# A change to a kernel

A Trainium2 kernel in raw Bass. Each change is traced through the code before it is run; then its result is given, and at the end why.

## The inputs

From the reference program:

~~~python
D_MODEL = 1024
BATCH = 1
SEQ = 512
DEPTH = 1
DEC_BATCH = 1
DEC_SEQ = 32
PAST_LEN = 128
CHUNK = 64
Q_BLOCK = 128
H_A = 8
DH_A = 64
WA = H_A * DH_A
H_B = 8
DK_B = 64
DV_B = 128
QK_B = H_B * DK_B
V_B = H_B * DV_B
CONV_W = 4
CONV_DIM = 2 * QK_B + V_B
N_GROUPS = 4
EXPERTS_PER_GROUP = 8
N_EXPERTS = N_GROUPS * EXPERTS_PER_GROUP
TOP_K = 2
D_EXPERT = 512
MOE_BLOCK = 128
EPS = 1e-6
IN_SPLITS = (WA, WA, WA, H_A, QK_B, QK_B, V_B, H_B, H_B, V_B, D_MODEL, D_MODEL)
D_IN = 3 * WA + H_A + 2 * QK_B + V_B + 2 * H_B + V_B + 2 * D_MODEL
kernel_name = "fox_gdn_hier_moe_streaming_step"
_drawn_inputs = setup_inputs
def setup_inputs(seed: int = 0) -> dict:
    key = jax.random.key(seed)
    ks = jax.random.split(key, 32)
    f32 = jnp.float32
    L = DEPTH
    def nrm(k, shape, scale):
        return jax.random.normal(k, shape, f32) * scale
    def gain(k, shape):
        return 1.0 + 0.05 * jax.random.normal(k, shape, f32)
    dt = jnp.exp(jax.random.uniform(ks[13], (L, H_B), f32, math.log(0.001), math.log(0.1)))
    return {
        "x_prompt": nrm(ks[0], (BATCH, SEQ, D_MODEL), 1.0),
        "x_sample": nrm(ks[1], (DEC_BATCH, DEC_SEQ, D_MODEL), 1.0),
        "cache_fox_k": nrm(ks[2], (L, DEC_BATCH, PAST_LEN, H_A, DH_A), 1.0),
        "cache_fox_v": nrm(ks[3], (L, DEC_BATCH, PAST_LEN, H_A, DH_A), 1.0),
        "cache_fox_logf": jax.nn.log_sigmoid(1.0 + jax.random.normal(ks[4], (L, DEC_BATCH, PAST_LEN, H_A), f32)),
        "state_gdn": nrm(ks[5], (L, DEC_BATCH, H_B, DK_B, DV_B), 0.1),
        "state_gdn_conv": nrm(ks[6], (L, DEC_BATCH, CONV_W - 1, CONV_DIM), 1.0),
        "g_mix": gain(ks[7], (L, D_MODEL)),
        "w_in": nrm(ks[8], (L, D_MODEL, D_IN), D_MODEL ** -0.5),
        "b_f": 1.0 + 0.1 * jax.random.normal(ks[9], (L, H_A), f32),
        "g_qnorm": gain(ks[10], (L, DH_A)),
        "g_knorm": gain(ks[11], (L, DH_A)),
        "w_conv": nrm(ks[12], (L, CONV_W, CONV_DIM), CONV_W ** -0.5),
        "a_log": jnp.log(jax.random.uniform(ks[14], (L, H_B), f32, 1.0, 16.0)),
        "dt_bias": dt + jnp.log(-jnp.expm1(-dt)),
        "g_onorm": gain(ks[15], (L, DV_B)),
        "b_gate": nrm(ks[16], (L, 2 * D_MODEL), 0.1),
        "w_br_a": nrm(ks[17], (L, WA, D_MODEL), WA ** -0.5),
        "w_br_b": nrm(ks[18], (L, V_B, D_MODEL), V_B ** -0.5),
        "w_out": nrm(ks[19], (L, D_MODEL, D_MODEL), D_MODEL ** -0.5),
        "g_ffn": gain(ks[20], (L, D_MODEL)),
        "w_grp": nrm(ks[21], (L, D_MODEL, N_GROUPS), D_MODEL ** -0.5),
        "b_grp": nrm(ks[22], (L, N_GROUPS), 0.01),
        "w_exp": nrm(ks[23], (L, D_MODEL, N_EXPERTS), D_MODEL ** -0.5),
        "b_exp": nrm(ks[24], (L, N_EXPERTS), 0.01),
        "w_e1": nrm(ks[25], (L, N_EXPERTS, D_MODEL, D_EXPERT), D_MODEL ** -0.5),
        "w_e3": nrm(ks[26], (L, N_EXPERTS, D_MODEL, D_EXPERT), D_MODEL ** -0.5),
        "w_e2": nrm(ks[27], (L, N_EXPERTS, D_EXPERT, D_MODEL), D_EXPERT ** -0.5),
    }
def setup_inputs(seed=0):
    import zlib
    import numpy as np
    out = dict(_drawn_inputs(seed))
    spreads = {}
    factors = {'b_grp': 2.777, 'b_exp': 4.275}
    for name, (base, spread) in spreads.items():
        noise = np.random.default_rng([zlib.crc32(name.encode()), seed]).standard_normal(out[name].shape)
        drawn = base * np.exp(spread * noise) if base else spread * noise
        out[name] = __import__('jax').numpy.asarray(drawn.astype(out[name].dtype))
    for name, factor in factors.items():
        out[name] = (out[name] * factor).astype(out[name].dtype)
    return out
~~~

## The kernel

This version passes the check below. Parts that the changes do not touch are left out, as marked.

~~~python
from contextlib import ExitStack
import concourse.bass as bass
from concourse import mybir
DT = mybir.dt
F32, F32R, I32, U32 = DT.float32, DT.float32r, DT.int32, DT.uint32
ALU = mybir.AluOpType
ACT = mybir.ActivationFunctionType
AX = mybir.AxisListType
D = 1024
KD = D // 128
NS, NP = 32, 512
NT = NS + NP
# ... lines 13 to 15 left out
DV = 128
PAST = 128
WA = H * DH
CONV_CH = 2 * H * DH + H * DV
CONV_W = 4
# ... lines 21 to 26 stand in the diff
EPS = 1e-6
RAWS, OPS = 3, 3
# ... lines 29 to 45 left out
class Marks:
    def __init__(self, sem, names):
        self.sem, self.at, self.made = sem, {n: i + 1 for i, n in enumerate(names)}, 0
# ... lines 49 to 52 left out
    def wait(self, eng, name):
        eng.wait_ge(self.sem, self.at[name])
class Chain:
    def __init__(self, eng, sem, start=0):
        self.eng, self.sem, self.n = eng, sem, start
# ... lines 58 to 61 left out
class Kernel:
# ... lines 63 to 65 left out
        self.live, self.at = [], {}
    def sb(self, name, shape, dt=F32, ctx=None, high=False):
        size = 4
        for n in shape[1:]:
            size *= n
        size = -(-size // 32) * 32
        low, top = -(-self.nc.sbuf_base // 32) * 32, self.nc.sbuf_top // 32 * 32
        at = top - size if high else low
        for a, b in sorted(self.live, reverse=high):
            if (at >= b) if high else (at + size <= a):
                break
            at = min(at, a - size) if high else max(at, b)
        assert low <= at <= top - size, (name, size, sorted(self.live))
        span = (at, at + size)
        self.live.append(span)
        (ctx or self.top).callback(self.live.remove, span)
        self.at[name] = at
        return self.nc.alloc_sbuf_tensor_at(name, shape, dt, offset=at)
    def over(self, name, shape, dt, of, skip=0):
        return self.nc.alloc_sbuf_tensor_at(name, shape, dt, offset=self.at[of] + skip)
    def sem(self, name, ctx=None):
        s = self.nc.alloc_semaphore(name=name)
        if ctx is None:
            self.stage_sems.append(s)
        return s
# ... lines 91 to 98 left out
    def chain(self, eng, which):
        c = self.chains.get(which)
        if c is None:
            c = self.chains[which] = Chain(eng, self.sem("own_" + which, self.top))
        c.eng = eng
        return c
def build(nc, ins, outs):
    k = Kernel(nc, ins, outs)
    k.chains = {}
    with k.top:
        for which in ("vector", "scalar"):
            k.chain(None, which)
        k.gathered = [k.sem(f"b_gathered{s}", k.top) for s in range(RING)]
        k.got = [k.sem(f"y_got{m}", k.top) for m in range(10)]
        k.late = k.sem("late_stores", k.top)
        k.bank = [k.top.enter_context(nc.psum_tensor(f"bank{b}", [128, 512], F32)) for b in range(8)]
        k.table = nc.dram_tensor("token_rows", [NT, D], F32).ap()
# ... lines 116 to 123 left out
        with ExitStack() as mixer:
            k.mixer = mixer
            k.ident, k.ones, k.striu = (k.sb(name, [128, 128]) for name in ("ident", "ones", "striu"))
# ... lines 127 to 131 left out
            with ExitStack() as k.stream_ctx:
# ... lines 133 to 137 left out
                late = {}
# ... lines 139 to 159 left out
                k.sb("late", [128, 2 * KD * NT + 2 * KD * 512], F32, tail)
# ... lines 161 to 170 left out
def start(k):
# ... lines 172 to 192 left out
    xn = k.sb("nt_xn", [128, 2, D], F32, k.stage)
# ... lines 194 to 198 left out
    gain, zeroed = k.sem("nt_gain"), k.sem("nt_zeroed")
# ... lines 200 to 204 left out
    with nc.Block() as block:
        @block.vector
        def _(v):
# ... lines 208 to 210 left out
            nc.vector.memset(k.striu[:], 1.0).then_inc(early, 1)
# ... lines 212 to 231 left out
            v.wait_ge(gain, 16)
# ... lines 233 to 244 left out
        def _(g):
            g.wait_ge(early, 1)
            g.affine_select(out=k.ident[:], in_=k.ident[:], compare_op=ALU.not_equal, fill=1.0, base=0,
                            pattern=[[1, 128]], channel_multiplier=-1).then_inc(ints, 1)
            g.affine_select(out=k.striu[:], in_=k.striu[:], compare_op=ALU.is_gt, fill=0.0, base=0,
                            pattern=[[1, 128]], channel_multiplier=-1).then_inc(ints, 1)
            g.memset(k.first_stream.raw[:, 0], 0.0).then_inc(zeroed, 1)
            g.wait_ge(filled, 1)
            g.affine_select(out=k.triu[:], in_=k.triu[:], compare_op=ALU.is_ge, fill=0.0, base=0,
                            pattern=[[1, 512]], channel_multiplier=-1).then_inc(done, 1)
            g.affine_select(out=k.later_neg[:], in_=k.later_neg[:], compare_op=ALU.is_ge, fill=NEG, base=0,
                            pattern=[[1, 128]], channel_multiplier=-1).then_inc(done, 1)
            g.affine_select(out=k.causal_neg[:], in_=k.causal_neg[:], compare_op=ALU.is_ge, fill=NEG, base=0,
                            pattern=[[-1, 128]], channel_multiplier=1).then_inc(done, 1)
            pairs = k.selpair[:].rearrange("r p (a m) -> r p a m", a=2)
            for n, base in enumerate((0, -32)):
                if n == 1:
                    g.wait_ge(done, 5)
                g.affine_select(out=k.sel[:], in_=k.sel[:], compare_op=ALU.not_equal, fill=1.0, base=base,
                                pattern=[[-1, 8], [0, 128]], channel_multiplier=1).then_inc(done, 1)
                g.affine_select(out=pairs, in_=pairs, compare_op=ALU.not_equal, fill=1.0, base=base,
                                pattern=[[-2, 4], [-1, 2], [0, 64]], channel_multiplier=1).then_inc(done, 1)
# ... lines 267 to 270 left out
        def _(sp):
            for t, (c0, n) in enumerate(TILES):
                src = i["x_sample"][0] if t == 0 else i["x_prompt"][0, 128 * (t - 1):128 * t, :]
                sp.dma_start(x[0:n, t, :], src).then_inc(x_loaded[t], 16)
                if t == 0:
                    sp.dma_start(g_mix[:], i["g_mix"].broadcast_to([128, D])).then_inc(gain, 16)
# ... lines 277 to 281 left out
            with nc.allow_non_contiguous_dma(reason="small parameters"):
# ... lines 283 to 295 left out
                for dst, src in loads:
                    sp.dma_start(dst, src).then_inc(k.small_in, 16)
                k.small_loads = 16 * len(loads)
        @block.scalar
        def _(a):
            c = k.chain(a, "scalar")
            a.wait_ge(early, 1)
            def squares(t):
# ... lines 304 to 306 left out
                nc.scalar.activation(rt[0:n, t:t + 1], stat[0:n, 0, t:t + 1], ACT.Sqrt, bias=k.eps[0:n, :],
                                     scale=1.0 / D).then_inc(rms, 1)
# ... lines 309 to 341 left out
    ctx = k.mixer
# ... lines 343 to 350 left out
    def __init__(self, k, name, chunks, ctx, emptier=None, sems=None, bank=None, behind=None):
# ... lines 352 to 356 left out
        self.hi = k.sem(name + "_hi", sems)
        self.lo = k.sem(name + "_lo", sems)
        self.half = k.sem(name + "_half", sems)
        self.bank = bank or (lambda c, h: k.bank[2 * (c % 2) + h])
# ... lines 361 to 366 left out
        before = sum(1 for j in range(c) if self.emptier[j] == self.emptier[c])
# ... lines 368 to 419 left out
        self.parts, at = {}, 0
# ... lines 421 to 433 left out
    ctx = k.conv_ctx
# ... lines 435 to 447 left out
        logged, rows, turned, copied = (k.sem("sm_" + n) for n in ("logged", "rows", "turned", "copied"))
# ... lines 449 to 580 left out
        T, c = self.items[j][0:2]
# ... lines 582 to 628 left out
    R, A, P4 = range(5), range(2), range(4)
# ... lines 630 to 632 left out
    tiles = lambda r: [0] * 4 if r == 0 else [1, 2, 3, 4]
# ... lines 634 to 645 left out
        sb = lambda name, shape, dt=F32: k.sb("g_" + name, shape, dt, ctx)
# ... lines 647 to 652 left out
        S, Sg = sb("states", [128, 2, 4, DV]), sb("state_grown", [128, 4, DV])
# ... lines 654 to 672 left out
        sem = lambda name: k.sem("g_" + name)
# ... lines 674 to 696 left out
        last_turned, last_kept = sem("last_turned"), sem("last_kept")
        staged = [sem(f"staged{s}") for s in A]
        B = k.bank[2:8]
        V, Ub, O, J = B[0:2], B[2], B[3:5], B[5]
        before, after = lambda t: S[:, (t + 1) % 2], lambda t: S[:, t % 2]
# ... lines 702 to 1126 left out
                def keep(name):
                    for c, h in fill.halves(name):
                        f, i = slice(h * HALF, (h + 1) * HALF), c - c0_ - 8
                        s.wait_ge(s_.half, 2 * c + h + 1)
                        if i >= 2 and h == 0:
                            s.wait_ge(staged[i % 2], 16 * (i // 2))
                        dst = k.fT[:, c - c0_, f] if i < 0 else stage[:, i % 2, f]
                        act(dst, s_.bank(c, h)[:, 0:HALF], ACT.Copy if i < 4 else ACT.Silu).then_inc(s_.emptied_of(c), 1)
                        s_.ahead(s, c, h)
                        if h == 1 and i >= 0:
                            s_.wait_emptied(s, c, 1)
                            s.dma_start(k.vz[i], stage[:, i % 2, :]).then_inc(staged[i % 2], 16)
# ... lines 1139 to 1325 left out
def head_rows(k):
    nc, ctx = k.nc, k.stage
    s_, fT, vt, kTs = k.first_stream, k.fT, k.vt, k.kTs
    sb = lambda name, shape: k.sb("f1_" + name, shape, F32, ctx)
# ... lines 1330 to 1338 left out
    loaded, tk, tv, kc, vc, past, pastc, rest, restc, v_out, v_in, vp_in, gate, hi = (
        k.sem("f1_" + n) for n in ("loaded", "tk", "tv", "kcopy", "vcopy", "past", "pastc", "rest", "restc", "v_out", "v_in", "vp_in",
                                   "gate", "hi"))
# ... lines 1342 to 1344 left out
    with nc.Block() as block:
# ... lines 1346 to 1459 left out
        def _(a):
# ... lines 1461 to 1463 left out
            def keep(name):
                for c, h in fill.halves(name):
                    keep_chunk(c, h)
# ... lines 1467 to 1498 left out
def fox_heads(k):
    nc, ctx = k.nc, k.stage
    s_, fT, vt, vp, kTs = k.first_stream, k.fT, k.vt, k.vp, k.kTs
    A = range(2)
# ... lines 1503 to 1512 left out
    sb = lambda name, shape, dt=F32: k.sb("f_" + name, shape, dt, ctx)
# ... lines 1514 to 1520 left out
    S, T, O, Z = k.bank[2:4], k.bank[4:6], k.bank[6], k.bank[7]
    sides = [(a, f) for a in A for f in (slice(0, SK), slice(SK, NK))]
    with nc.Block() as block:
# ... lines 1524 to 1608 left out
        def _(v):
            own = k.chain(v, "vector")
            def branch(name):
                for c, h in fill.halves(name):
                    if c in BRANCH_B:
# ... lines 1614 to 1616 left out
                        v.wait_ge(s_.half, 2 * c + h + 1)
# ... lines 1618 to 1660 left out
        def _(a):
            def keep(name):
                for c, h in fill.halves(name):
                    if c in GATE_B:
                        b = GATE_B.index(c)
                        if h == 0:
                            s_.wait_emptied(a, BRANCH_B[b - 4], 1)
                        keep_gate(k, a, c, h, k.sgb[:, b % 4, :], 8 + b)
                    s_.ahead(a, c, h)
            def spread(p, i):
# ... lines 1671 to 1674 left out
                nc.scalar.activation(ncb[:, p % 2, x, f], Z[:, 0:f.stop - f.start], ACT.Copy).then_inc(biasc, 1)
# ... lines 1676 to 1697 left out
            def high(j):
# ... lines 1699 to 1701 left out
                nc.scalar.activation(k.yah[:, p, c0:c0 + n], O[:, 0:n], ACT.Copy).then_inc(outh, 1)
# ... lines 1703 to 1715 left out
def mixed_rows(k):
    nc, ctx = k.nc, k.stage
# ... lines 1718 to 1722 left out
    with nc.Block() as block:
# ... lines 1724 to 1750 left out
        def _(a):
            for c in range(KD):
# ... lines 1753 to 1759 left out
                for h in range(2):
                    a.wait_ge(s_.half, 2 * (g + 1) + h + 1)
# ... lines 1762 to 1764 left out
                nc.scalar.activation(ms[:, 0, c, :], tmp[:, c % 2, 0:NS], ACT.Copy, scale=0.5).then_inc(high, 1)
# ... lines 1766 to 1768 left out
        def _(v):
            for c in range(KD):
# ... lines 1771 to 1774 left out
                for h in range(2):
                    f = slice(h * HALF, (h + 1) * HALF)
                    v.wait_ge(s_.half, 2 * (g + 1) + h + 1)
# ... lines 1778 to 1787 left out
class OutStream:
    def __init__(self, k, ctx):
# ... lines 1790 to 1794 left out
        self.hi, self.lo, self.used, self.x_loaded = (k.sem("o_" + n, ctx) for n in ("hi", "lo", "used", "x_loaded"))
# ... lines 1796 to 1804 left out
    def split_hi(self, a, j):
# ... lines 1806 to 1808 left out
        self.k.nc.scalar.activation(self.whi[:, j % KD, :], self.raw[:, j % KD, :], ACT.Copy).then_inc(self.hi, 1)
    def split_lo(self, g, j):
        g.wait_ge(self.hi, self.turn[j] + 1)
        self.k.nc.gpsimd.tensor_tensor(self.wlo[:, j % KD, :], self.raw[:, j % KD, :], self.whi[:, j % KD, :].bitcast(F32),
                                       ALU.subtract).then_inc(self.lo, 1)
# ... lines 1814 to 1819 left out
    def first_half(self, pe, d):
        pe.wait_ge(self.lo, self.turn[d] + 1)
# ... lines 1822 to 1824 left out
    def second_half(self, pe, bank, t, first):
        for d in range(KD):
            if first:
                pe.wait_ge(self.lo, self.turn[KD + d] + 1)
# ... lines 1829 to 1833 left out
def expert_tensors(k):
    nc, ctx = k.nc, k.experts
    sem = lambda name: k.sem(name, ctx)
    k.w1, k.w3, k.w2 = [], [], []
    k.w1_loaded, k.w3_loaded, k.w2_loaded = ([sem(f"{w}_loaded{s}") for s in range(RING)] for w in ("w1", "w3", "w2"))
    for s in range(RING - 1):
        k.w1.append(k.sb(f"e_w1_{s}", [128, KD, FE], F32, k.rings))
        k.w3.append(k.sb(f"e_w3_{s}", [128, KD, FE], F32, k.rings))
        k.w2.append(k.sb(f"e_w2_{s}", [128, FE // 128, D], F32, k.rings))
    s, size = RING - 1, 4 * KD * FE
# ... lines 1844 to 1861 stand in the diff
    k.br = k.sb("b_router", [128, NL], F32, k.routing)
def load_router(k, sp):
    with k.nc.allow_non_contiguous_dma(reason="router columns"):
        for dst, src in ((k.wr[:, :, 0:GROUPS], k.i["w_grp"][0].rearrange("(k p) n -> p k n", p=128)),
# ... lines 1866 to 1870 left out
            sp.dma_start(dst, src).then_inc(k.router_loaded, 16)
# ... lines 1872 to 1874 left out
def load_weights(k, sp, name, tiles, loaded, e, slot):
    src = expert_matrix(k, name, e).rearrange("(p k) n -> p (k n)", p=128)
    sp.dma_start(tiles[slot][:].rearrange("p k n -> p (k n)"), src).then_inc(loaded[slot], 16)
# ... lines 1878 to 1880 left out
def load_down(k, sp, e, slot):
    src = expert_matrix(k, "w_e2", e).rearrange("(a p b) n -> p a (b n)", a=2, p=128)
    sp.dma_start(k.w2[slot][:].rearrange("p (a b) n -> p a (b n)", a=2), src).then_inc(k.w2_loaded[slot], 16)
def project_and_choose(k):
    nc, ctx, o = k.nc, k.stage, k.out_stream
    V = nc.vector
# ... lines 1887 to 1893 stand in the diff
    made, padded, zeroed, based, weighed, added0, added1, squared, rms, normed, tabled, turned, moved, scored, biased, chosen, \
        counted, ranked, listed, projected, cleared, tabulated, inverted = (k.sem("c_" + n) for n in (
            "made", "padded", "zeroed", "based", "weighed", "added0", "added1", "squared", "rms", "normed", "tabled", "turned", "moved",
            "scored", "biased", "chosen", "counted", "ranked", "listed", "projected", "cleared", "tabulated", "inverted"))
    sums = both[:, 0:2, :].rearrange("p a e -> p (a e)")
    P, TA, TB, L, C, S = k.bank[0:2], k.bank[2], k.bank[3], k.bank[4:6], k.bank[6], k.bank[7]
    slot = lambda i: i % 2 if i < 4 else 2
    tiles = [(i, t, TILES[t][0], TILES[t][1]) for i, t in enumerate(ORDER)]
    with nc.Block() as block:
# ... lines 1903 to 1916 left out
            load_down(k, sp, RING - 1, RING - 1)
        @block.gpsimd
# ... lines 1919 to 1928 stand in the diff
                if i == 4:
# ... lines 1930 to 1938 stand in the diff
        def _(a):
            def move(i, n, h, bank):
# ... lines 1941 to 1952 left out
                nc.scalar.activation(junk[0:n, :], k.x[0:n, t, 0:512], ACT.Square, accum_out=s0[0:n, t:t + 1]).then_inc(squared, 1)
                a.wait_ge(squared, i + 1)
# ... lines 1955 to 1961 stand in the diff
                    a.wait_ge(projected, 5)
# ... lines 1963 to 1967 left out
                nc.scalar.activation(rt[0:n, t:t + 1], s1[0:n, t:t + 1], ACT.Sqrt, bias=s0[0:n, t:t + 1],
                                     scale=1.0 / D).then_inc(rms, 1)
# ... lines 1970 to 1979 left out
        def _(pe):
# ... lines 1981 to 2001 left out
            def count(i, n):
# ... lines 2003 to 2006 left out
                nc.tensor.matmul(C[0:n, 0:NE], k.striu[0:n, 0:n], both[0:n, slot(i), :], start=(i == 0), stop=True).then_inc(counted, 1)
            def place(i, n):
                pe.wait_ge(ranked, i + 1)
                for j in range(2):
                    at = 2 * NE * (i == 4) + NE * j
# ... lines 2012 to 2041 left out
        def _(v):
# ... lines 2043 to 2045 left out
            V.memset(k.gm[:], 0.0)
# ... lines 2047 to 2059 stand in the diff
            v.wait_ge(squared, 5)
            V.tensor_scalar(s0[:], s0[:], 1.0 / D, EPS, ALU.mult, ALU.add).then_inc(based, 1)
            def ranks(i):
# ... lines 2063 to 2065 left out
                for j in range(2):
                    V.tensor_scalar(b1[0:n, j, :], k.oh[0:n, j, t, :], k.token[0:n, t:t + 1], None, ALU.mult)
                v.wait_ge(counted, i + 1)
                for j in range(2):
                    last = V.tensor_tensor_reduce(out=(tmp, em)[j][0:n, :], in0=k.oh[0:n, j, t, :], in1=C[0:n, 0:NE], scale=1.0, scalar=0.0,
# ... lines 2071 to 2077 stand in the diff
                    c(V.tensor_scalar(em[0:n, :], r1[1][0:n, 0:NE], k.oh[0:n, 1, t, 0:1], None, ALU.mult))
                    c(V.scalar_tensor_tensor(out=k.first_oh[:, 0:NE], in0=r1[0][0:n, 0:NE], scalar=k.oh[0:n, 0, t, 0:1],
                                             in1=em[0:n, :], op0=ALU.mult, op1=ALU.add))
                    c(V.tensor_scalar(em[0:n, :], r1[1][0:n, NE:SLOTS], k.oh[0:n, 1, t, 0:1], None, ALU.mult))
                    c(V.scalar_tensor_tensor(out=k.first_oh[:, NE:SLOTS], in0=r1[0][0:n, NE:SLOTS], scalar=k.oh[0:n, 0, t, 0:1],
                                             in1=em[0:n, :], op0=ALU.mult, op1=ALU.add))
            for i, t, c0, n in tiles:
# ... lines 2085 to 2109 left out
                V.tensor_tensor(both[rows, slot(i), :], k.oh[rows, 0, t, :], k.oh[rows, 1, t, :], ALU.add).then_inc(chosen, 1)
                v.wait_ge(chosen, i + 1)
                op = V.tensor_tensor(run[:, (i + 1) % 2, :], run[:, i % 2, :], both[:, slot(i), :], ALU.add)
                if i < 4:
                    c(op)
                else:
# ... lines 2116 to 2128 stand in the diff
    nc = k.nc
    V = nc.vector
    FH, NF = FE // 2, FE // 128
# ... lines 2132 to 2138 stand in the diff
        xT = k.sb("b_xT", [128, KD, SLOTS], F32, ctx)
        act = k.sb("b_silu", [128, FH], F32, ctx)
        hm = k.sb("b_hidden", [128, FH], F32, ctx)
# ... lines 2142 to 2148 stand in the diff
        blk, more, tv = T("blk", 10), T("more", 10), T("tokens", 2, 5)
        r1 = k.over("m_rank_oh", [128, 10, 2 * SLOTS], F32, "late", 12 * KD * FE + 4 * RING * D)
        last_oh = k.over("m_last_oh", [128, 5, 2 * SLOTS], F32, "late", 12 * KD * FE + 4 * RING * D)
        last_rows = k.over("m_last_rows", [128, 5, 128], F32, "late", 12 * KD * FE + 4 * RING * D + 40 * SLOTS)
        nothing = k.over("b_nothing", [128, D // 2], F32, "c_xn", 2 * D)
        ohw = T("last_weight", 2, 5)
        other = k.over("m_other", [128, 2 * SLOTS], F32, "m_tmp")
        b1, cmpj, ejf = T("blk_oh", 10, MORE), k.over("m_cmpj", [128, MORE, NE], F32, "c_xn"), T("ejf", MORE)
        names = ("index", "turned", "copied", "first", "up", "silu", "hidden", "hturned", "hcopied", "down", "out")
        index, turned, copied, first, up, silu, hidden, hturned, hcopied, down, out = (k.sem("b_" + n) for n in names)
        aimed, targets, diffs, exps, coded, listed, planned, all_in, added, summed = (k.sem("m_" + n) for n in (
            "aimed", "targets", "diffs", "exps", "coded", "listed", "planned", "all_in", "added", "summed"))
        blank, blanked, last_made, last_turned, last_kept, last_in, finished = (k.sem("m_" + n) for n in (
            "blank", "blanked", "last_made", "last_turned", "last_kept", "last_in", "finished"))
        gathered = k.gathered
# ... lines 2164 to 2170 stand in the diff
                eng.wait_ge(sem, value)
        def fetch(g, b, slot, n, prev):
            wait(g, turned, prev + 1)
# ... lines 2174 to 2182 stand in the diff
            nc.gpsimd.tensor_copy(to[:, slot:slot + 1], k.dst[:, bass.ds(column, 1)]).then_inc(aimed, 1)
            g.wait_ge(aimed, b + 1)
            nc.gpsimd.tensor_tensor(spare[:, 2:3], k.one[0:SLOTS, :], k.one[0:SLOTS, :], ALU.add)
            g.indirect_dma_start(out=k.ytok, out_offset=bass.IndirectOffsetOnAxis(ap=to[:, slot:slot + 1], axis=0),
                                 in_=y[:, slot, :], in_offset=None, bounds_check=4 * NT - 1, oob_is_err=False)\
                .then_inc(stored[slot], 16)
# ... lines 2189 to 2204 stand in the diff
            wait(pe, hidden, b)
            for bank, w, loaded, made in ((1, k.w1, k.w1_loaded, first), (2, k.w3, k.w3_loaded, up)):
                pe.wait_ge(loaded[slot], 16 * n + 16)
                for d in range(KD):
                    for a in range(2):
                        last = nc.tensor.matmul(k.bank[bank][sl[a], 0:FH], xT[:, d, :], w[slot][:, d, FH * a:FH * a + FH],
                                                start=(d == 0), stop=(d == KD - 1))
                last.then_inc(made, 1)
            pe.wait_ge(hidden, b + 1)
            for c in range(2):
                last = nc.tensor.transpose(k.bank[3][:, 128 * c:128 * c + 128], hm[:, c:FH:2], k.ident[:])
            last.then_inc(hturned, 1)
            pe.wait_ge(hcopied, b + 1)
            pe.wait_ge(k.w2_loaded[slot], 16 * n + 16)
# ... lines 2219 to 2224 left out
        def scalar_part(a, b, slot, n, prev):
# ... lines 2226 to 2229 left out
            wait(a, stored[slot], 16 * n)
            nc.scalar.activation(y[:, slot, :], k.bank[4][:], ACT.Copy).then_inc(out, 1)
        def vector_part(v, b, slot, n, prev):
            v.wait_ge(turned, b + 1)
            wait(v, up, b)
            nc.vector.tensor_tensor(xT[:], k.bank[0][:].rearrange("p (k s) -> p k s", k=KD),
                                    k.gain[:].unsqueeze(2).broadcast_to([128, KD, SLOTS]), ALU.mult).then_inc(copied, 1)
            v.wait_ge(silu, b + 1)
            v.wait_ge(up, b + 1)
            wait(v, hturned, b)
            nc.vector.tensor_tensor(hm[:], act[:], k.bank[2][:, 0:FH], ALU.mult).then_inc(hidden, 1)
            v.wait_ge(hturned, b + 1)
# ... lines 2242 to 2250 left out
        def run_blocks(eng, part, beside=lambda s: None):
# ... lines 2252 to 2254 left out
            eng.wait_ge(planned, 1)
# ... lines 2256 to 2277 left out
        with nc.Block() as block:
            @block.sync
            def _(sp):
                for b in range(RING, 2 * EARLY):
                    loads(sp, b, b, b % RING, b - RING)
                sp.wait_ge(planned, 1)
# ... lines 2284 to 2295 left out
                for m, t in enumerate(ORDER):
                    c0, rows = TILES[t]
                    sp.wait_ge(finished, 2 * m + 2)
                    dst = k.o["y_s"][0] if t == 0 else k.o["y_p"][0, 128 * (t - 1):128 * t, :]
                    sp.dma_start(dst, k.x[0:rows, t, :]).then_inc(summed, 16)
                sp.wait_ge(summed, 80)
                sp.wait_ge(k.late, 16 * 4)
            @block.gpsimd
# ... lines 2304 to 2312 stand in the diff
                    scatter(g, b - RING, b % RING, b - RING)
                g.wait_ge(blank, 1)
                g.indirect_dma_start(out=k.ytok, out_offset=bass.IndirectOffsetOnAxis(ap=k.dst[:, NE - 1:NE], axis=0),
                                     in_=nothing[:], in_offset=None, bounds_check=4 * NT - 1, oob_is_err=False)\
                    .then_inc(blanked, 16)
                g.wait_ge(planned, 1)
# ... lines 2319 to 2335 left out
                nc.gpsimd.tensor_tensor(spare[:, 3:4], k.one[0:SLOTS, :], k.one[0:SLOTS, :], ALU.add).then_inc(all_in, 1)
            @block.tensor
            def _(pe):
                def beside(b):
                    if b == NE - 2:
                        pe.wait_ge(last_made, 1)
                        for t, (c0, n) in enumerate(TILES):
                            place = k.bank[5][:, 128 * (t - 1):128 * t] if t else k.bank[6][:, 0:NS]
                            last = nc.tensor.transpose(place, last_oh[0:n, t, :], k.ident[0:n, 0:n])
                        last.then_inc(last_turned, 1)
                    if b != 4:
                        return
                    pe.wait_ge(coded, 1)
# ... lines 2349 to 2355 left out
                pe.wait_ge(last_kept, 1)
# ... lines 2357 to 2366 left out
            def _(a):
                a.wait_ge(diffs, 1)
                nc.scalar.activation(gd[:], gd[:], ACT.Exp).then_inc(exps, 1)
                nc.scalar.activation(e2[:], e2[:], ACT.Exp).then_inc(exps, 1)
                def beside(b):
                    if b == NE - 2:
                        a.wait_ge(last_turned, 1)
                        nc.scalar.activation(last_rows[:, 1:5, :], k.bank[5][:].rearrange("p (t n) -> p t n", t=4), ACT.Copy)
                        nc.scalar.activation(last_rows[:, 0, 0:NS], k.bank[6][:, 0:NS], ACT.Copy).then_inc(last_kept, 1)
                run_blocks(a, scalar_part, beside)
            @block.vector
# ... lines 2378 to 2388 stand in the diff
                        v.wait_ge(exps, 2)
                        c(V.tensor_reduce(gs[:], gd[:], AX.X, ALU.add))
# ... lines 2391 to 2407 left out
                    if b == 2:
# ... lines 2409 to 2414 left out
                        c(V.scalar_tensor_tensor(out=s_[:], in0=q[:], scalar=-float(SLOTS), in1=pairs(k.rank[:]),
                                                 op0=ALU.mult, op1=ALU.add))
                        c(V.scalar_tensor_tensor(out=blk[:], in0=q[:], scalar=-1.0, in1=obr[:], op0=ALU.add, op1=ALU.add))
                        c(V.tensor_scalar(more[:], q[:], 0.5, None, ALU.is_gt))
# ... lines 2419 to 2425 stand in the diff
                        V.tensor_tensor(b1[:], b1[:], pairs(tv[:]).unsqueeze(2).broadcast_to([128, 10, MORE]), ALU.mult)\
                            .then_inc(coded, 1)
                    if b == 4:
                        c(V.tensor_tensor(cmpj[:], oi[:, 1].unsqueeze(1).broadcast_to([128, MORE, NE]),
# ... lines 2430 to 2460 stand in the diff
                c(V.tensor_tensor(which[:], which[:], S[:, 2 * NE:4 * NE], ALU.add))
                aim(which, NE, k.dst[:, 0:NE]).then_inc(targets, 1)
# ... lines 2463 to 2500 left out
~~~

## The check

Each version is built for the chip and then run in the instruction-level simulator with its race detector on. The run must end, and the outputs must be finite and agree with the reference within bounds. A version can fail by a data race, a semaphore race, a deadlock, NaN or inf, wrong values, a read of memory that it has not written, or a refusal by the build. The simulator fills memory that was never written with NaN and refuses most reads of bytes that still belong to an earlier tile. The race detector takes semaphore waits and drains, with what follows from them, as order. Queue order serves between TensorE's matmuls and transposes, except in the row-tile case below; on another engine it does not order a compute instruction's write after an earlier compute instruction's read, whatever the distance. It also counts as data races, when nothing orders them, two engines on one PSUM bank and 32-partition quadrant, reads included; two matmuls from different row tiles of one tiling mode into one bank and quadrant; and two Pool instructions in which different Q7 cores both read or both write the same 16 partitions, the cores being counted from each operand's start partition. A wait on an engine's compute instruction covers its earlier compute instructions. Most reads of SBUF or PSUM bytes last written under another tensor's name are refused, padding included.

## Change 1, to the kernel above

~~~diff
--- before.py
+++ after.py
@@ -21,6 +21,7 @@
 NCC = CONV_CH // 128
 NE, GROUPS, PER_GROUP, FE = 32, 4, 8, 512
 SLOTS = 64
+SPREAD = SLOTS // 16
 MORE = (2 * NT - 1) // SLOTS
 NB = NE + MORE
 RING = 3
@@ -1844,18 +1845,20 @@
     k.w1.append(k.over(f"e_w1_{s}", [128, KD, FE], F32, "late", 0))
     k.w3.append(k.over(f"e_w3_{s}", [128, KD, FE], F32, "late", size))
     k.w2.append(k.over(f"e_w2_{s}", [128, FE // 128, D], F32, "late", 2 * size))
-    k.xg = k.over("b_rows", [SLOTS, RING, D], F32, "late", 3 * size)
+    k.xg = k.over("b_rows", [128, RING, D // 2], F32, "late", 3 * size)
+    k.halves = k.table.rearrange("t (two n) -> (t two) n", two=2)
     k.router_loaded = sem("router_loaded")
-    k.idx = k.sb("slot_token", [SLOTS, NB], I32, ctx)
+    k.idx = k.sb("slot_token", [128, NB], I32, ctx)
     k.dst = k.sb("slot_target", [128, NB], I32, ctx)
     k.eid = k.sb("more_expert", [1, MORE], I32, ctx)
     k.nmore = k.sb("more_blocks", [1, 1], I32, ctx)
     k.wt = k.sb("token_weight", [128, 5, 2], F32, ctx)
     keep = lambda name, *dims: k.sb("c_" + name, [128] + list(dims), F32, ctx)
     k.lg, k.gm, k.em8, k.rank = keep("logits", 5, NL), keep("gmax", 5, 8), keep("emax", 5, 8), keep("rank", 2, 5)
-    k.oh, k.iota, k.token, k.total = keep("oh", 2, 5, NE), keep("iota", 2 * SLOTS), keep("token", 5), keep("total", NE)
+    k.oh, k.iota, k.token, k.total = keep("oh", 2, 5, NE), keep("iota", NE), keep("token", 5), keep("total", NE)
+    k.slots, k.half = keep("slots", 2 * SLOTS), keep("half", 2)
     k.xn, k.first_oh = keep("xn", D), k.sb("c_first_oh", [NS, SLOTS], F32, ctx)
-    k.first_idx, k.last_tabled = k.sb("c_first_idx", [SLOTS, 1], I32, ctx), sem("last_tabled")
+    k.first_idx, k.last_tabled = k.sb("c_first_idx", [128, 1], I32, ctx), sem("last_tabled")
     k.gain = k.sb("g_ffn_runs", [128, KD], F32, ctx)
     k.gcol = k.sb("g_ffn_cols", [128, KD], F32, k.routing)
     k.wr = k.sb("w_router", [128, KD, NL], F32, k.routing)
@@ -1887,7 +1890,7 @@
     T = lambda name, *dims, dt=F32: k.sb("c_" + name, [128] + list(dims), dt, ctx)
     xn, junk, xT = k.xn, T("squares", 512), [T(f"xT{m}", 4, 128) for m in range(3)]
     s0, s1, rt, rr = T("sum0", 5), T("sum1", 5), T("root", 5), T("rms", 5)
-    iN, token_i = T("iota_i", 2, SLOTS, dt=I32), T("token_i", 5, dt=I32)
+    iN, sN, token_i = T("iota_i", NE, dt=I32), T("slot_i", 2 * SLOTS, dt=I32), T("token_i", 5, dt=I32)
     gi, gf, pen, em, ei, ef = T("gidx", 8, dt=U32), T("gsel", 1), T("penalty", GROUPS), T("em", NE), T("eidx", 8, dt=U32), T("esel", 2)
     both, run, tmp = T("both", 3, NE), T("run", 2, NE), T("tmp", NE)
     r1, b1 = [T(f"rank_oh{j}", 2 * SLOTS) for j in range(2)], T("blk_oh", 2, NE)
@@ -1919,10 +1922,12 @@
         def _(g):
             g.memset(k.wr[:], 0.0).then_inc(padded, 1)
             g.memset(k.br[:], NEG).then_inc(padded, 1)
-            g.iota(iN[:], pattern=[[0, 2], [1, SLOTS]], base=0, channel_multiplier=0).then_inc(made, 1)
-            g.iota(token_i[:], pattern=[[128, 5]], base=-128 - NT, channel_multiplier=1).then_inc(made, 1)
-            g.wait_ge(made, 2)
-            g.iota(token_i[:, 0:1], pattern=[[0, 1]], base=NP - NT, channel_multiplier=1).then_inc(made, 1)
+            g.iota(iN[:], pattern=[[1, NE]], base=0, channel_multiplier=0).then_inc(made, 1)
+            g.iota(sN[:].rearrange("p (a g r) -> p a g r", a=2, r=SPREAD), pattern=[[0, 2], [1, SLOTS // SPREAD], [SLOTS // SPREAD, SPREAD]],
+                   base=0, channel_multiplier=0).then_inc(made, 1)
+            g.iota(token_i[:], pattern=[[256, 5]], base=-256 - 2 * NT, channel_multiplier=2).then_inc(made, 1)
+            g.wait_ge(made, 3)
+            g.iota(token_i[:, 0:1], pattern=[[0, 1]], base=2 * NP - 2 * NT, channel_multiplier=2).then_inc(made, 1)
             for j in (2 * KD - 2, 2 * KD - 1):
                 o.split_lo(g, j)
             for i, t, c0, n in tiles:
@@ -1930,9 +1935,9 @@
                     g.wait_ge(cleared, 1)
                     g.wait_ge(tabled, 64)
                     g.wait_ge(tabulated, 1)
-                    g.indirect_dma_start(out=k.xg[:, 0, :], out_offset=None, in_=k.table[0:NP, :],
+                    g.indirect_dma_start(out=k.xg[:, 0, :], out_offset=None, in_=k.halves[0:2 * NP, :],
                                          in_offset=bass.IndirectOffsetOnAxis(ap=k.first_idx[:], axis=0),
-                                         bounds_check=NP - 1, oob_is_err=False).then_inc(k.gathered[0], 16)
+                                         bounds_check=2 * NP - 1, oob_is_err=False).then_inc(k.gathered[0], 16)
                 g.wait_ge(normed, i + 1)
                 g.dma_start(k.table[ROW0[t]:ROW0[t] + n, :], xn[0:n, :]).then_inc(k.last_tabled if i == 4 else tabled, 16)
         @block.scalar
@@ -1955,7 +1960,7 @@
             move(0, tiles[0][3], 0, TA)
             a.wait_ge(based, 1)
             def clear(s):
-                nc.scalar.activation(k.xg[:, s, :], k.ident[0:SLOTS, SLOTS:SLOTS + 1].broadcast_to([SLOTS, D]), ACT.Copy)\
+                nc.scalar.activation(k.xg[:, s, :], k.striu[:, 0:1].broadcast_to([128, D // 2]), ACT.Copy)\
                     .then_inc(cleared, 1)
             for i, t, c0, n in tiles:
                 if i == 4:
@@ -2047,13 +2052,17 @@
             V.memset(k.em8[:], 0.0)
             V.memset(k.rank[:], 0.0)
             V.memset(k.oh[:], 0.0)
+            for a in range(2):
+                for x in range(2):
+                    V.memset(k.half[64 * a:64 * a + 64, x:x + 1], 2.0 * (x + 1) * NT + a)
             V.memset(both[:], 0.0)
             c(V.memset(run[:], 0.0))
             v.wait_ge(o.x_loaded, 32)
             for i, t, c0, n in tiles:
                 V.tensor_tensor(k.x[0:n, t, 0:512], k.x[0:n, t, 0:512], k.bank[2 + t][0:n, :], ALU.add).then_inc(added0, 1)
-            v.wait_ge(made, 3)
-            V.tensor_copy(k.iota[:].rearrange("p (a s) -> p a s", a=2), iN[:])
+            v.wait_ge(made, 4)
+            V.tensor_copy(k.iota[:], iN[:])
+            V.tensor_copy(k.slots[:], sN[:])
             c(V.tensor_copy(k.token[:], token_i[:]))
             v.wait_ge(k.router_loaded, 16 * 6)
             V.tensor_tensor(k.wr[:], k.wr[:], k.gcol[:].unsqueeze(2).broadcast_to([128, KD, NL]), ALU.mult).then_inc(weighed, 1)
@@ -2071,7 +2080,7 @@
                                                   op0=ALU.mult, op1=ALU.add, accum_out=k.rank[0:n, j, t:t + 1])
                 c(last)
                 for j in range(2):
-                    last = V.tensor_scalar(r1[j][0:n, :], k.iota[0:n, :], k.rank[0:n, j, t:t + 1], None, ALU.is_equal)
+                    last = V.tensor_scalar(r1[j][0:n, :], k.slots[0:n, :], k.rank[0:n, j, t:t + 1], None, ALU.is_equal)
                 last.then_inc(ranked, 1)
                 if i == 4:
                     v.wait_ge(ranked, 5)
@@ -2116,13 +2125,13 @@
                     op.then_inc(chosen, 1)
                 if i == 4:
                     v.wait_ge(listed, 4)
-                    c(V.tensor_copy(sums[0:SLOTS], S[0:SLOTS, 0:2 * NE]))
-                    V.scalar_tensor_tensor(out=k.first_idx[:], in0=sums[0:SLOTS, 0:1], scalar=float(NT),
-                                           in1=sums[0:SLOTS, NE:NE + 1], op0=ALU.add, op1=ALU.add).then_inc(tabulated, 1)
+                    c(V.tensor_copy(sums, S[:, 0:2 * NE]))
+                    V.scalar_tensor_tensor(out=k.first_idx[:], in0=sums[:, 0:1], scalar=k.half[:, 0:1],
+                                           in1=sums[:, NE:NE + 1], op0=ALU.add, op1=ALU.add).then_inc(tabulated, 1)
             ranks(4)
             v.wait_ge(listed, 5)
-            c(V.tensor_tensor(sums[0:SLOTS], sums[0:SLOTS], S[0:SLOTS, 2 * NE:4 * NE], ALU.add))
-            V.scalar_tensor_tensor(out=k.idx[:, 0:NE], in0=sums[0:SLOTS, 0:NE], scalar=float(NT), in1=sums[0:SLOTS, NE:2 * NE],
+            c(V.tensor_tensor(sums, sums, S[:, 2 * NE:4 * NE], ALU.add))
+            V.scalar_tensor_tensor(out=k.idx[:, 0:NE], in0=sums[:, 0:NE], scalar=k.half[:, 0:1], in1=sums[:, NE:2 * NE],
                                    op0=ALU.add, op1=ALU.add)
             c(V.tensor_copy(k.total[:], L[1][:, 0:NE]))
 def expert_blocks(k):
@@ -2132,7 +2141,7 @@
     STEPS, EARLY = NE // RING, 2 * RING
     further = -(-NT // SLOTS)
     with ExitStack() as ctx:
-        at = k.sb("b_index", [SLOTS, RING], I32, ctx)
+        at = k.sb("b_index", [128, RING], I32, ctx)
         to = k.sb("b_target", [128, RING], I32, ctx)
         spare = k.sb("b_spare", [SLOTS, 4], F32, ctx)
         xg = k.xg
@@ -2142,7 +2151,7 @@
         hT = k.sb("b_hiddenT", [128, 2, 128], F32, ctx)
         y = k.sb("b_y", [128, RING, D // 2], F32, ctx)
         T = lambda name, *dims: k.sb("m_" + name, [128] + list(dims), F32, ctx)
-        which, half, second, target = T("sums", 2 * NE), T("half", 1), T("second", NE), T("target", NE)
+        which, second, target = T("sums", 2 * NE), T("second", NE), T("target", NE)
         gd, e2, gs, wa = T("gdiff", 5, GROUPS), T("e2", 5), T("gsum", 5), T("wa", 5)
         full, cmpt, ov, oi, ob = T("full", further - 1), T("cmpt", NE, further - 1), T("over", NE), T("cum", 2, NE), T("before", NE)
         tmp, obr, cmpq, q, s_ = T("tmp", 10, NE), T("obr", 10), T("cmpq", 10, further - 1), T("q", 10), T("s", 10)
@@ -2164,7 +2173,7 @@
         stored = [k.sem(f"b_stored{s}") for s in range(RING)]
         lo, hi = slice(0, 64), slice(64, 128)
         sl = (lo, hi)
-        S, M, R = k.bank[7], k.bank[6], k.bank[5:7]
+        S, M, R = k.bank[7], k.bank[6], k.bank[5]
         placed, joined = (k.sem("b_" + n) for n in ("placed", "joined"))
         def wait(eng, sem, value):
             if not isinstance(value, int) or value > 0:
@@ -2174,9 +2183,9 @@
             nc.gpsimd.tensor_copy(at[:, slot:slot + 1], k.idx[:, bass.ds(b, 1)]).then_inc(index, 1)
             g.wait_ge(index, b + 1 - RING)
             nc.gpsimd.tensor_tensor(spare[:, 0:1], k.one[0:SLOTS, :], k.one[0:SLOTS, :], ALU.add)
-            g.indirect_dma_start(out=xg[:, slot, :], out_offset=None, in_=k.table,
+            g.indirect_dma_start(out=xg[:, slot, :], out_offset=None, in_=k.halves,
                                  in_offset=bass.IndirectOffsetOnAxis(ap=at[:, slot:slot + 1], axis=0),
-                                 bounds_check=NT - 1, oob_is_err=False).then_inc(gathered[slot], 16)
+                                 bounds_check=2 * NT - 1, oob_is_err=False).then_inc(gathered[slot], 16)
             g.wait_ge(gathered[slot], 16 * n + 16)
         def scatter(g, b, slot, column):
             g.wait_ge(out, b + 1)
@@ -2189,16 +2198,17 @@
         def turn(pe, b, slot, n):
             pe.wait_ge(gathered[slot], 16 * n + 16)
             wait(pe, copied, b)
-            nc.tensor.matmul(k.bank[0][:, 0:64], xg[:, slot, 0:128], k.ident[0:64, 0:64], start=True, stop=True)
+            nc.tensor.matmul(k.bank[0][:, 0:64], xg[lo, slot, 0:128], k.ident[lo, lo], start=True, stop=True)
             for d in range(1, KD):
-                last = nc.tensor.transpose(k.bank[0][:, 64 * d:64 * d + 64], xg[:, slot, 128 * d:128 * d + 128],
-                                           k.ident[0:64, 0:64])
+                a = d // 4
+                last = nc.tensor.transpose(k.bank[0][:, 64 * d:64 * d + 64], xg[sl[a], slot, 128 * (d % 4):128 * (d % 4) + 128],
+                                           k.ident[sl[a], sl[a]])
             return last
         def place_first(pe):
             for h in range(2):
-                nc.tensor.matmul(R[h][0:SLOTS, :], k.first_oh[:], k.xn[0:NS, 512 * h:512 * h + 512], start=True, stop=True)\
-                    .then_inc(placed, 1)
-            pe.wait_ge(joined, 2)
+                last = nc.tensor.matmul(R[sl[h], :], k.first_oh[:], k.xn[0:NS, 512 * h:512 * h + 512], start=True, stop=True)
+            last.then_inc(placed, 1)
+            pe.wait_ge(joined, 1)
         def products(pe, b, slot, n, prev):
             turn(pe, b, slot, n).then_inc(turned, 1)
             pe.wait_ge(copied, b + 1)
@@ -2304,9 +2314,9 @@
             def _(g):
                 g.wait_ge(k.last_tabled, 16)
                 for b in range(1, RING):
-                    g.indirect_dma_start(out=xg[:, b, :], out_offset=None, in_=k.table,
+                    g.indirect_dma_start(out=xg[:, b, :], out_offset=None, in_=k.halves,
                                          in_offset=bass.IndirectOffsetOnAxis(ap=k.idx[:, b:b + 1], axis=0),
-                                         bounds_check=NT - 1, oob_is_err=False).then_inc(gathered[b], 16)
+                                         bounds_check=2 * NT - 1, oob_is_err=False).then_inc(gathered[b], 16)
                 g.wait_ge(targets, 1)
                 for b in range(RING, EARLY + RING):
                     fetch(g, b, b % RING, b // RING, b - RING)
@@ -2378,11 +2388,10 @@
             def _(v):
                 c = k.chain(v, "vector")
                 def aim(bank, n, dst):
-                    c(V.tensor_scalar(second[:, 0:n], bank[:, 0:n], 0.0, -float(NT), ALU.not_equal, ALU.mult))
+                    c(V.tensor_scalar(second[:, 0:n], bank[:, 0:n], 0.0, -2.0 * NT, ALU.not_equal, ALU.mult))
                     c(V.tensor_tensor(target[:, 0:n], second[:, 0:n], bank[:, 0:n], ALU.add))
-                    c(V.tensor_tensor(target[:, 0:n], target[:, 0:n], bank[:, n:2 * n], ALU.add))
-                    c(V.tensor_scalar(target[:, 0:n], target[:, 0:n], 2.0, half[:], ALU.mult, ALU.add))
-                    return V.tensor_copy(dst, target[:, 0:n])
+                    return V.scalar_tensor_tensor(out=dst, in0=target[:, 0:n], scalar=k.half[:, 1:2], in1=bank[:, n:2 * n],
+                                                  op0=ALU.add, op1=ALU.add)
                 def beside(b):
                     pairs = lambda ap: ap.rearrange("p j t -> p (j t)")
                     if b == 0:
@@ -2419,7 +2428,7 @@
                         c(V.tensor_tensor(tv[:], more[:].rearrange("p (j t) -> p j t", j=2),
                                           k.token[:].unsqueeze(1).broadcast_to([128, 2, 5]), ALU.mult))
                     if b == 3:
-                        V.tensor_tensor(r1[:], k.iota[:].unsqueeze(1).broadcast_to([128, 10, 2 * SLOTS]),
+                        V.tensor_tensor(r1[:], k.slots[:].unsqueeze(1).broadcast_to([128, 10, 2 * SLOTS]),
                                         s_[:].unsqueeze(2).broadcast_to([128, 10, 2 * SLOTS]), ALU.is_equal)
                         c(V.tensor_tensor(b1[:], k.iota[:, 0:MORE].unsqueeze(1).broadcast_to([128, 10, MORE]),
                                           blk[:].unsqueeze(2).broadcast_to([128, 10, MORE]), ALU.is_equal))
@@ -2430,31 +2439,28 @@
                                           k.iota[:, 0:MORE].unsqueeze(2).broadcast_to([128, MORE, NE]), ALU.is_le))
                         c(V.tensor_reduce(ejf[:], cmpj[:], AX.X, ALU.add))
                         c(V.tensor_copy(k.eid[:], ejf[0:1, :]))
-                        c(V.tensor_copy(k.nmore[:], oi[0:1, 1, NE - 1:NE]))
                     if b == 5:
                         v.wait_ge(listed, 1)
-                        c(V.tensor_scalar(second[0:SLOTS, 0:MORE], M[0:SLOTS, 0:MORE], float(NT), None, ALU.add))
-                        c(V.tensor_tensor(k.idx[:, NE:], second[0:SLOTS, 0:MORE], M[0:SLOTS, MORE:2 * MORE], ALU.add))
-                        aim(M, MORE, k.dst[:, NE:]).then_inc(planned, 1)
+                        c(V.tensor_copy(which[:, 0:2 * MORE], M[:, 0:2 * MORE]))
+                        V.scalar_tensor_tensor(out=k.idx[:, NE:], in0=which[:, 0:MORE], scalar=k.half[:, 0:1],
+                                               in1=which[:, MORE:2 * MORE], op0=ALU.add, op1=ALU.add)
+                        c(aim(which, MORE, k.dst[:, NE:]))
+                        V.tensor_copy(k.nmore[:], oi[0:1, 1, NE - 1:NE]).then_inc(planned, 1)
                         c(V.tensor_tensor(ohw[:], k.oh[:, :, :, NE - 1], k.wt[:].rearrange("p t j -> p j t"), ALU.mult))
                         for t in range(5):
-                            V.tensor_scalar(last_oh[:, t, :], k.iota[:], k.rank[:, 0, t:t + 1], ohw[:, 0, t:t + 1],
+                            V.tensor_scalar(last_oh[:, t, :], k.slots[:], k.rank[:, 0, t:t + 1], ohw[:, 0, t:t + 1],
                                             ALU.is_equal, ALU.mult)
-                            c(V.tensor_scalar(other[:], k.iota[:], k.rank[:, 1, t:t + 1], ohw[:, 1, t:t + 1],
+                            c(V.tensor_scalar(other[:], k.slots[:], k.rank[:, 1, t:t + 1], ohw[:, 1, t:t + 1],
                                               ALU.is_equal, ALU.mult))
                             last = V.tensor_tensor(last_oh[:, t, :], last_oh[:, t, :], other[:], ALU.add)
                             if t < 4:
                                 c(last)
                         last.then_inc(last_made, 1)
                 v.wait_ge(k.gathered[0], 16)
-                for h in range(2):
-                    f = slice(512 * h, 512 * h + 512)
-                    v.wait_ge(placed, h + 1)
-                    V.tensor_tensor(xg[:, 0, f], xg[:, 0, f], R[h][0:SLOTS, :], ALU.add).then_inc(joined, 1)
+                v.wait_ge(placed, 1)
+                V.tensor_tensor(xg[:, 0, :], xg[:, 0, :], R[:], ALU.add).then_inc(joined, 1)
                 v.wait_ge(k.last_tabled, 16)
                 V.memset(nothing[:], 0.0).then_inc(blank, 1)
-                c(V.memset(half[0:64, :], 4.0 * NT))
-                c(V.memset(half[64:128, :], 4.0 * NT + 1.0))
                 V.tensor_tensor(gd[:], k.lg[:, :, 0:GROUPS], k.gm[:, :, 0:1].broadcast_to([128, 5, GROUPS]), ALU.subtract)
                 V.tensor_tensor(e2[:], k.em8[:, :, 1], k.em8[:, :, 0], ALU.subtract).then_inc(diffs, 1)
                 c(V.tensor_copy(which[:], S[:, 0:2 * NE]))
~~~

### Trace

1. The hunks, in diff order.
 - `SPREAD = SLOTS // 16` is 4.
 - `k.xg` becomes [128, RING, 512] at "late" + 3·size. `k.halves` views `token_rows` as 1088 rows of 512.
 - `k.idx` and `k.first_idx` go to 128 partitions. `k.iota` shrinks to NE, and `k.slots` and `k.half` are new.
 - `sN` is new beside `iN`, the `token_i` iotas are doubled, and `made` gets a fourth increment.
 - The first gather reads `k.halves[0:2 * NP, :]`.
 - `clear` reads `k.striu[:, 0:1]`.
 - Vector memsets fill `k.half`, `made` is waited to 4, and `k.slots` is copied.
 - `r1`, `sums`, `first_idx` and `idx` move to the new layout.
 - `at` has 128 rows, the local `half` goes, and `R` is bank 5 alone.
 - `fetch` gathers half rows.
 - `turn` reads partitions 0–63 and 64–127 of `xg`.
 - `place_first` writes both halves of bank 5 with one `placed`.
 - The first gathers of blocks 1 and 2, `aim`, step 5 of the planning, and the join change with it.

2. Token codes. For t ≥ 1 the iota gives 256t − 256 − 1088 + 2p = 2·(128(t−1)+p) − 2·NT. For t = 0 it gives 1024 − 1088 + 2p = 2·(NP+p) − 2·NT. Adding `k.half[:, 0]` = 1088 + a gives 2·token + a, which is row (t two) of `k.halves`. An empty slot gives 1088 or 1089, above `bounds_check` 1087. In the first gather a sample token's slot still reads as empty and gives 1088 or 1089, above 1023, so it is skipped and the cleared zero stays. The indices are right.

3. Targets. The old form was 2·(b0 − NT·nz + b1) + 4NT + a. The new form is −2NT·nz + b0 + (4NT + a) + b1 with b0 and b1 doubled. `2.0 * (x + 1) * NT + a` at x = 1 is 4NT + a. Both forms are equal, and an empty slot stays at 2176 or more, past 4·NT − 1 = 2175.

4. Is `slots` a permutation of 0..63? The view is (a g r) with r of 4 and g of 16, and the steps are 0, 1, 16. Position 4g + r holds g + 16r: position 0 holds 0, position 1 holds 16, position 4 holds 1, position 63 holds 15 + 48 = 63. Both 64-wide copies agree. `r1`, `first_oh`, `last_oh` and the later `r1` all compare with `k.slots`, so gather, join and scatter use one placement.

5. `made`: iN, sN and token_i give 3. Pool waits for 3 and overwrites `token_i[:, 0:1]` for the fourth. Vector waits for 4. This closes at once.

6. Does `clear` write zeros? `k.striu` keeps 1 where j − p > 0 and gets 0 elsewhere. In column 0, −p > 0 is false for every p, so all 128 values are 0. The buffer is now 6144 bytes a partition against 12288, so it ends before "late" + 3·size + 12288, where `r1` lies. No new neighbour is met in the free dimension.

7. Widened `sums`. Vector writes `both[:, 0:2, :]` on all partitions after `v.wait_ge(listed, 4)`. PE queue order puts the counts that read tiles in slots 0 and 1 before the placements that increment `listed`, and tile 4 uses slot 2. S is read on 128 partitions, as `c(V.tensor_copy(which[:], S[:, 0:2 * NE]))` already does. Nothing is left open here.

8. Planning at b == 5. MORE is 1087 // 64 = 16, so `which[:, 0:2 * MORE]` takes 32 of 64 columns and `k.iota[:, 0:MORE]` fits in 32. `k.idx`, `k.dst` and then `k.nmore` are written before `planned`, whose increment sits on the last of them. A wait on it covers the earlier Vector instructions.

9. `place_first`. Both matmuls have K = 32 from partition 0, so one row position, and they write columns at partitions 0–63 and 64–127 of bank 5. The column tiles differ and the quadrants are disjoint. `last.then_inc(placed, 1)` comes after both, and PE queue order covers the first. Vector reads `R[:]` after `placed` 1, and PE waits `joined` 1. `xg[:, 0, :]` is ordered by `k.gathered[0]` and `joined`. The join holds.

10. `turn`, block 0. The first matmul uses `xg[lo, slot, 0:128]` with `k.ident[lo, lo]`: K = 64, row position 0, output bank 0 columns 0–63 on 128 partitions. d = 1, 2 and 3 have a = 0 and stay at row position 0, columns 64–255. d = 4 has a = 1: `xg[sl[1], 0, 0:128]` and `k.ident[sl[1], sl[1]]` start at partition 64, so row position 64, output `k.bank[0][:, 256:320]`, again all 128 partitions. d = 5 to 7 follow at row position 64, up to column 511. The feature order is right: chunk d is columns 128·(d % 4) of half d // 4.

11. Does anything order d = 3 against d = 4? Both are 64-row tiles of one tiling mode, in different row halves of the array, and both write all four quadrants of bank 0. The loop has no wait and no increment between them; `turn(...).then_inc(turned, 1)` stands only on the last. `wait(pe, copied, b)` is before the first matmul. The Trainium skill's PSUM page says that different row tiles cannot access the same PSUM bank at once and that software must synchronise them, and that such writes raise a collision or give silently wrong sums. The check's queue order is excepted across row tiles. The disjoint columns 192–255 and 256–319 do not help, because the conflict is by bank and quadrant.

12. Could the old form have had this? Before the change every operand was `xg[:, slot, ...]` of 64 partitions with `k.ident[0:64, 0:64]`, so all eight had row position 0 and queue order served. The conflict is new, and each of the blocks repeats it: block 0 with slot 0, a middle block 16 with slot 1, and the last. It also exists backwards, but there `copied` separates d = 7 of one block from d = 0 of the next.

13. The operands themselves are legal: lhsT and identity start on the same partition 64, the output is one bank, and the identity square [64:128, 64:128] has ones on its diagonal, so the values would be right if ordered.

14. Weighing. Indices, targets, permutation, join and planning all close. The unordered pair in `turn` is on every schedule, from the first block on, before any output is compared. The forecast is a data race: two row tiles writing bank 0 in the same quadrants.

Verdict before the run: it fails with a data race (chance of passing: 10 in 100).

### Result

The version failed with a data race.

~~~text
PsumBankConflict: PSUM bank conflict (core 0): PE WRITE(bank0) and the earlier PE WRITE(bank0) both use PSUM bank 0, partitions 0-31, and nothing orders them: the earlier instruction is PE instruction #4495 and engine PE is only synchronized with PE instructions through #4491. PSUM collision: two Tensor Engine matmuls from different row tiles (stationary operands at SBUF partitions 0 and 64, tiling mode 64x128) write the same PSUM bank quadrant (partitions 0-127 and 0-127) without ordering. The PE array runs different row tiles of one tiling mode concurrently; on trn2 this is NRT error 1004 (PSUM_COLLISION) at 4 or more fp32 columns per matmul and silently wrong sums at 1-2 columns.
Prior Instruction I-9693 :  PE Matmult out=[dt.float32@bank0_set+192:[[512, 128], [1, 64]]] in=[dt.float32@ident_49_set:[[128, 64], [1, 64]], dt.float32@b_rows_8399_set+384:[[1536, 64], [1, 128]]] start_tensor_calc=True stop_tensor_calc=True is_transpose=True tile_size=(64, 128) tile_position=(0, 0) 
Current Instruction I-9694 :  PE Matmult out=[dt.float32@bank0_set+256:[[512, 128], [1, 64]]] in=[dt.float32@ident_49_set+8256:[[128, 64], [1, 64]], dt.float32@b_rows_8399_set+98304:[[1536, 64], [1, 128]]] start_tensor_calc=True stop_tensor_calc=True is_transpose=True tile_size=(64, 128) tile_position=(64, 0) 
~~~

## Trying a fix

Step 11 found this: in `turn`, the earlier write I-9693, at bank 0 offset 192 and position (0, 0), is `d` = 3; the current I-9694, at offset 256 and position (64, 0), is `d` = 4. Completion of `d` = 3 must precede `d` = 4.

~~~diff
--- before.py
+++ after.py
@@ -2175,5 +2175,5 @@
         sl = (lo, hi)
         S, M, R = k.bank[7], k.bank[6], k.bank[5]
-        placed, joined = (k.sem("b_" + n) for n in ("placed", "joined"))
+        placed, joined, crossed = (k.sem("b_" + n) for n in ("placed", "joined", "crossed"))
         def wait(eng, sem, value):
             if not isinstance(value, int) or value > 0:
@@ -2201,4 +2201,7 @@
             nc.tensor.matmul(k.bank[0][:, 0:64], xg[lo, slot, 0:128], k.ident[lo, lo], start=True, stop=True)
             for d in range(1, KD):
+                if d == 4:
+                    last.then_inc(crossed, 1)
+                    pe.wait_ge(crossed, b + 1)
                 a = d // 4
                 last = nc.tensor.transpose(k.bank[0][:, 64 * d:64 * d + 64], xg[sl[a], slot, 128 * (d % 4):128 * (d % 4) + 128],
~~~

The increment on `d` = 3 covers the earlier row-0 writes, and PE waits for it before row position 64 begins. Backwards, `copied` already separates the blocks. Each `turn` adds one increment, so `b + 1` counts like `turned` does. One more semaphore is needed, and its total rests on left-out lines. A second fault could stand behind the first, in the scatter or the planning, though the traced indices and orders close. Chance of passing: 85 in 100.

The patched version passed the check.

The run confirms that ordering `d` = 3 before `d` = 4 through `crossed` ends the collision and that the semaphore fits; the patched version was not run on a chip. This cures the fault. It gives up any overlap between the two row positions inside a block. One 128-partition transpose per chunk pair would stay in one row tile, but either its output or Vector's copy into `xT` would need another column order; that is untested.

## Why change 1 failed

The rule is on the Trainium skill's PSUM page: different row tiles of one tiling mode may not write one bank and quadrant unordered, disjoint columns included, and software has to supply the order. Before the change 64-partition rows with `k.ident[0:64, 0:64]` kept each block's transposes in one row tile, where queue order serves. A chip would meet the fault too: 64 fp32 columns per transpose is above the 4 from which that page gives error 1004.

The trace in hindsight. The forecast before the first run was right. Steps 10 and 11 decided it with the exact pair, and step 12 explained why the old form was safe. The patched version keeps the recoded indices, the slot permutation, `clear` from `k.striu`, the single `placed` and the planning order, and it passes, so none of these brought a second failure of the check. It also keeps the one-bank form of `turn`, so the run bears out the claim of step 13 that the values are right once ordered.

To carry over. When a change moves the operands of some matmuls or transposes to another start partition, list the row tile of each TensorE write and check that writes from different row tiles of one tiling mode go to different banks or quadrants, or are ordered by a wait or an explicit drain; disjoint columns are not enough.
